# A change to a kernel

A Trainium2 kernel in Tile. Each change is traced through the code before it is run; then its result is given, and at the end why.

## The inputs

From the reference program:

~~~python
D_MODEL = 1024
BATCH = 1
SEQ = 256
DEPTH = 1
N_HEADS = 8
HEAD_DIM = 64
ATTN_WIDTH = N_HEADS * HEAD_DIM
MOBA_BLOCK = 256
MOBA_TOPK = 3
Q_CHUNK = 64
ROPE_THETA = 500000.0
ROT_DIM = HEAD_DIM // 4
CONV_GROUPS = 8
CONV_WIDTH = 512
CONV_K = 3
D_FF = 2816
FFN_CONV_K = 3
GATE_WIDTH = 2 * D_MODEL
IN_WIDTH = 3 * ATTN_WIDTH + 3 * CONV_WIDTH + GATE_WIDTH
DEEPNORM_ALPHA = (2.0 * DEPTH) ** 0.25
DEEPNORM_BETA = (8.0 * DEPTH) ** -0.25
LN_EPS = 1e-5
kernel_name = "hybrid_moba_shortconv_convffn_deepnorm"
_drawn_inputs = setup_inputs
def setup_inputs(seed: int = 0) -> dict:
    key = jax.random.key(seed)
    ks = jax.random.split(key, 16)
    f32 = jnp.float32
    nrm = lambda k, shape, s: jax.random.normal(k, shape, f32) * s
    return {
        "x": jax.random.normal(ks[0], (BATCH, SEQ, D_MODEL), f32),
        "positions": jnp.broadcast_to(jnp.arange(SEQ, dtype=jnp.int32), (BATCH, SEQ)),
        "w_in": nrm(ks[1], (DEPTH, D_MODEL, IN_WIDTH), D_MODEL ** -0.5),
        "b_gate": nrm(ks[2], (DEPTH, GATE_WIDTH), 0.1),
        "w_attn_out": nrm(ks[3], (DEPTH, ATTN_WIDTH, D_MODEL), ATTN_WIDTH ** -0.5),
        "conv_w_mix": nrm(ks[4], (DEPTH, CONV_K, CONV_WIDTH), CONV_K ** -0.5),
        "w_conv_out": nrm(ks[5], (DEPTH, CONV_WIDTH, D_MODEL), CONV_WIDTH ** -0.5),
        "w_o": nrm(ks[6], (DEPTH, D_MODEL, D_MODEL), DEEPNORM_BETA * D_MODEL ** -0.5),
        "ln1_g": 1.0 + nrm(ks[7], (DEPTH, D_MODEL), 0.02),
        "ln1_b": nrm(ks[8], (DEPTH, D_MODEL), 0.02),
        "w_up": nrm(ks[9], (DEPTH, D_MODEL, 2 * D_FF), D_MODEL ** -0.5),
        "conv_w_ffn": nrm(ks[10], (DEPTH, FFN_CONV_K, 2 * D_FF), FFN_CONV_K ** -0.5),
        "w_down": nrm(ks[11], (DEPTH, D_FF, D_MODEL), DEEPNORM_BETA * D_FF ** -0.5),
        "ln2_g": 1.0 + nrm(ks[12], (DEPTH, D_MODEL), 0.02),
        "ln2_b": nrm(ks[13], (DEPTH, D_MODEL), 0.02),
    }
def setup_inputs(seed=0):
    import zlib
    import numpy as np
    out = dict(_drawn_inputs(seed))
    spreads = {}
    factors = {'b_gate': 5.188, 'ln1_g': 2.749, 'ln1_b': 2.867, 'ln2_g': 2.891, 'ln2_b': 2.747}
    for name, (base, spread) in spreads.items():
        noise = np.random.default_rng([zlib.crc32(name.encode()), seed]).standard_normal(out[name].shape)
        drawn = base * np.exp(spread * noise) if base else spread * noise
        out[name] = __import__('jax').numpy.asarray(drawn.astype(out[name].dtype))
    for name, factor in factors.items():
        out[name] = (out[name] * factor).astype(out[name].dtype)
    return out
~~~

## The kernel

This version passes the check below. Parts that the changes do not touch are left out, as marked.

~~~python
import math
from contextlib import ExitStack
import concourse.bass as bass
import concourse.tile as tile
from concourse import mybir
from concourse._compat import with_exitstack
F32 = mybir.dt.float32
F32R = mybir.dt.float32r
BF16 = mybir.dt.bfloat16
I32 = mybir.dt.int32
AF = mybir.ActivationFunctionType
ALU = mybir.AluOpType
P = 128
S = 256
D = 1024
KT = D // P
H = 8
HD = 64
AW = 512
CW = 512
DFF = 2816
NP = DFF // P
ALPHA = 2.0 ** 0.25
EPS = 1e-5
SCALE = 1.0 / math.sqrt(HD)
NEG = -1e30
INV_FREQ = [1.0, 0.1939227432012558, 0.03760603070259094, 0.007292664609849453,
            0.0014142135623842478, 0.00027424818836152554, 5.318295734468848e-05,
            1.0313385246263351e-05]
TWO_PI = 6.283185307179586
PI_LO = 3.1415925
MAGIC = 12582912.0
def two_pi_parts(n, bits):
    parts, rest = [], TWO_PI
    for _ in range(n):
        e = math.floor(math.log2(rest))
        q = 2.0 ** (e - bits + 1)
        c = math.floor(rest / q) * q
        parts.append(c)
        rest -= c
    parts.append(rest)
    return parts
CHUNK = 1024
PIECES = {c: (0, 512, 1024) for c in (1, 3, 5)}
OFF_V, OFF_B, OFF_C, OFF_H, OFF_G = 2 * AW, 3 * AW, 3 * AW + CW, 3 * AW + 2 * CW, 3 * AW + 3 * CW
TAIL = 8
GATES = ((0, 0), (1, 0), (0, 1), (1, 1))
GROUPS = NP // 2
def ffn_order():
    order = []
    for c in range(1, GROUPS):
        order.append(("u", c))
        if c in DOWN_AFTER:
            order.append(("d", DOWN_AFTER.index(c)))
    done = sum(kind == "d" for kind, _ in order)
    return order + [("d", d) for d in range(done, GROUPS)]
DOWN_AFTER = (3, 5, 7, 9)
FFN_ORDER = ffn_order()
def plan():
    chunks, units, first = [], [], {}
    def chunk(*us):
        for k, n, blocks in us:
            assert k * n in (S, CHUNK)
            chunks.append([len(units)])
            units.append((len(units), 0, k, n, blocks))
    def mark(name):
        first[name] = len(units)
    def cols(w, c0):
        chunk(*[(8, P, [(w, 0, 8, c0 + u * P, c0 + (u + 1) * P)]) for u in range(2)])
    def rows(w, k):
        chunk(*[(1, D, [(w, k + u, k + u + 1, 0, D)]) for u in range(2)])
    mark("qk")
    for k in range(KT):
        chunk((1, S, [("xT", k, k + 1, 0, S)]), (2, 512, [("w_in", k, k + 1, 0, 1024)]))
    def wide(w, c0):
        for half in range(2):
            chunk(*[(2, 512, [(w, k, k + 2, c0, c0 + 512)]) for k in (4 * half, 4 * half + 2)])
# ... lines 78 to 90 left out
    for kind, c in [("u", 0)] + FFN_ORDER:
# ... lines 92 to 95 left out
        for half in range(2):
            chunk(*[(2, 512, [("w_up", k, k + 1, c0, c0 + 256)
                              for k in (4 * half + 2 * u, 4 * half + 2 * u + 1)
                              for c0 in (256 * c, DFF + 256 * c)]) for u in range(2)])
    return chunks, units, first
def transfers(chunks, units):
    out, at = [], 0
    for c, us in enumerate(chunks):
        end = units[us[-1]][1] + units[us[-1]][2] * units[us[-1]][3]
        cuts = PIECES.get(c, (0, end))
        assert cuts[-1] == end
        out.append([])
        for a, b in zip(cuts, cuts[1:]):
            out[c].append((a, b, at))
            at += P * (b - a)
    return out
@with_exitstack
def layer_kernel(ctx: ExitStack, tc: tile.TileContext, x, wpack, cpack, b_gate, ln1_g, ln1_b, ln2_g, ln2_b, out):
    nc = tc.nc
    cst = ctx.enter_context(tc.tile_pool(name="cst", bufs=1))
    big = ctx.enter_context(tc.tile_pool(name="big", bufs=1))
    wp = ctx.enter_context(tc.tile_pool(name="wp", bufs=1))
    tmp = ctx.enter_context(tc.tile_pool(name="tmp", bufs=1))
    psum = ctx.enter_context(tc.tile_pool(name="psum", bufs=4, space=bass.MemoryType.PSUM))
    single = ExitStack()
    ps_pool = single.enter_context(tc.tile_pool(name="ps", bufs=4, space=bass.MemoryType.PSUM))
    ctx.enter_context(tc.manual_schedule())
    def acc_bank(name):
        return psum.tile([P, 512], F32, tag="acc", name=name)
    def ps_bank(name):
        return ps_pool.tile([P, 512], F32, tag="ps", name=name)
    def scratch(shape, name, bufs=None, tag="scr"):
        return tmp.tile(shape, F32, tag=tag, name=name, bufs=bufs or 5)
    RAW_BUFS, HL_BUFS, PR_BUFS = 6, 9, 4
    TURN = nc.sync
    chunks, plan_units, U = plan()
    blocks = transfers(chunks, plan_units)
    units = [dict(chunk=c, off=off, shape=(k, n), h=None, l=None) for c, off, k, n, _ in plan_units]
    raws = []
    TN = {}
    HOMES = {U["wo"]: ("xT", 0, 2), U["wo"] + 1: ("xT", 1, 2), U["u", 0] + 3: ("e8", 0, 1)}
    def issue_dma(c):
        while len(raws) <= c and len(raws) < len(chunks):
            i = len(raws)
            if i < U[OFF_B] and i % 2 == 0:
                t = scratch([P, S], f"x{i // 2}")
            else:
                t = wp.tile([P, CHUNK], F32, tag="raw", name=f"raw{i}", bufs=RAW_BUFS)
            raws.append(t)
            for a, b, off in blocks[i]:
                nc.sync.dma_start(t[:, a:b], wpack[off:off + P * (b - a)].rearrange("(p n) -> p n", p=P))
    def order_for(u):
        c = u + RAW_BUFS - 1
        issue_dma(max(c, min(2 * c - u, U[OFF_B] - 1)) if u < U[OFF_B] else c)
    def alloc(u, part, tag):
        k, n = units[u]["shape"]
        home = HOMES.get(u)
        if home:
            tag, i, count = home
            if (tag, "w") not in TN:
                TN[tag, "w"] = big.tile([P, 2 * count, CHUNK], F32R, tag=tag, name=f"w_{tag}")
            units[u][part] = TN[tag, "w"][:, 2 * i + (part == "l")].rearrange("p (k n) -> p k n", k=k)
            return
        t = wp.tile([P, CHUNK + 2], F32R, tag=tag, name=f"{tag}{u}", bufs=HL_BUFS)
        units[u][part] = t[:, 0:k * n].rearrange("p (k n) -> p k n", k=k)
        units[u]["+" + part] = t
    def split_start(u):
        order_for(u)
        alloc(u, "h", "wh")
        alloc(u, "l", "wl")
    SUMS = {u: (e + 2 * (d - GROUPS)) % TAIL for d in range(GROUPS - TAIL // 2, GROUPS) for e in range(2) for u in [U["d", d] + e]}
    def split_h(u):
        order_for(u)
        alloc(u, "h", "wh")
        nc.scalar.activation(units[u]["h"], raw_of(u), AF.Copy)
        if u in SUMS:
            j = SUMS[u]
            nc.scalar.activation(scratch([P, 512], f"sum{j}"), raw_of(u)[:, 0, 512:1024], AF.Copy,
                                 accum_out=rowsum[:, j:j + 1])
    def split_l(u):
        alloc(u, "l", "wl")
        nc.vector.tensor_tensor(units[u]["l"], raw_of(u), units[u]["h"].bitcast(F32), op=ALU.subtract)
        if u in SUMS:
            j = SUMS[u]
            h, l = (units[u]["+" + part][:, CHUNK:CHUNK + 2] for part in "hl")
            both = rowsum[:, j:j + 1].to_broadcast([P, 2])
            nc.gpsimd.tensor_copy(h, both)
            nc.gpsimd.tensor_tensor(l, both, h.bitcast(F32), op=ALU.subtract)
    def raw_of(u):
        un = units[u]
        k, n = un["shape"]
        return raws[un["chunk"]][:, un["off"]:un["off"] + k * n].rearrange("p (k n) -> p k n", k=k)
    def split_part(u, k0, k1, eng=None):
        un = units[u]
        hl_split(un["h"][:, k0:k1], un["l"][:, k0:k1], raw_of(u)[:, k0:k1], eng)
    def split(u, eng=None):
        if u < len(units) and units[u]["h"] is None:
            split_start(u)
            split_part(u, 0, units[u]["shape"][0], eng)
    def hl_split(h, l, src, eng=None):
        nc.scalar.activation(h, src, AF.Copy)
        (eng or nc.vector).tensor_tensor(l, src, h.bitcast(F32), op=ALU.subtract)
    ones = nc.const_aps.tensor(1.0, [P, P], BF16)
    ident = cst.tile([P, P], F32, name="ident")
    nc.gpsimd.memset(ident, 0.0)
    nc.gpsimd.affine_select(out=ident, in_=ident, compare_op=ALU.not_equal, fill=1.0, base=0,
                            pattern=[[-1, P]], channel_multiplier=1)
    issue_dma(3)
    warm = ps_bank("warm")
    def warm_up(n):
        for i in range(n):
            nc.tensor.matmul(warm[:, 0:P], ones, ones, start=True, stop=True)
    warm_up(34)
    mask = tmp.tile([P, 512], F32, tag="gb", name="mask", bufs=2)
    nc.gpsimd.memset(mask[:, 0:384], 0.0)
    nc.gpsimd.affine_select(out=mask[:, 256:384], in_=mask[:, 256:384], compare_op=ALU.is_ge, fill=NEG, base=0,
                            pattern=[[-1, P]], channel_multiplier=1)
    nc.gpsimd.affine_select(out=mask[:, 0:128], in_=mask[:, 0:128], compare_op=ALU.is_ge, fill=NEG, base=0,
                            pattern=[[-1, P]], channel_multiplier=1)
    MASK = [mask[:, 0:128], mask[:, 128:384]]
    PCOL = [slice(0, 128), slice(128, 384)]
    neghalf = cst.tile([P, 1], F32, name="neghalf")
    nc.gpsimd.memset(neghalf, -0.5)
    neghalf2 = cst.tile([P, 1], F32, name="neghalf2")
    rowsum = cst.tile([P, TAIL + 2], F32, name="rowsum")
    mean = cst.tile([P, 4], F32, name="mean")
    invf = cst.tile([P, 8], F32, name="invf")
    for i, f in enumerate(INV_FREQ):
        nc.gpsimd.memset(invf[:, i:i + 1], f)
    consts = cst.tile([P, 146], F32, name="consts")
    posi = consts[:, 144:146].bitcast(I32)
    xT = big.tile([P, KT, 2, S], F32R, tag="xT", name="xT")
    xh, xl = xT[:, :, 0], xT[:, :, 1]
    def w_ffn(tap, j):
        return consts[:, tap * 44 + j:tap * 44 + j + 1]
    def w_mix(tap, j):
        return consts[:, 132 + tap * 4 + j:133 + tap * 4 + j]
    cs = cst.tile([P, 2, 2, 8], F32, name="cs")
    RT = {}
    def rope_tables(step):
        if step == 0:
            posf = cst.tile([P, 2], F32, name="posf")
            nc.vector.tensor_copy(posf, posi)
            RT["a"] = taps[0][:, 0, 1:17].rearrange("p (t f) -> p t f", t=2)
            nc.vector.tensor_tensor(RT["a"], posf[:, :, None].to_broadcast([P, 2, 8]),
                                    invf[:, None, :].to_broadcast([P, 2, 8]), op=ALU.mult)
            RT["n"], RT["r"] = (taps[0][:, 0, c:c + 32].rearrange("p (i t f) -> p i t f", i=2, t=2) for c in (17, 49))
        ang, n, r = RT["a"], RT["n"], RT["r"]
        parts = two_pi_parts(6, 4)
        if step == 0:
            for f, ph in ((0, 0.25), (1, 0.0)):
                nc.vector.tensor_scalar(n[:, f], ang, 1.0 / TWO_PI, ph, op0=ALU.mult, op1=ALU.add)
            nc.vector.tensor_scalar(n, n, MAGIC, MAGIC, op0=ALU.add, op1=ALU.subtract)
        elif step == 1:
            for f in range(2):
                nc.vector.scalar_tensor_tensor(r[:, f], n[:, f], -parts[0], ang, op0=ALU.mult, op1=ALU.add)
            for c in parts[1:3]:
                nc.vector.scalar_tensor_tensor(r, n, -c, r, op0=ALU.mult, op1=ALU.add)
        else:
            for c in parts[3:]:
                nc.vector.scalar_tensor_tensor(r, n, -c, r, op0=ALU.mult, op1=ALU.add)
            nc.vector.tensor_scalar(r[:, 0], r[:, 0], math.pi / 2, None, op0=ALU.add)
            nc.vector.tensor_scalar(r, r, PI_LO, -PI_LO, op0=ALU.min, op1=ALU.max)
            nc.scalar.activation(cs, r, AF.Sin)
    def mm3(o, ah, al, bh, bl, start, stop):
        nc.tensor.matmul(o, ah, bh, start=start, stop=False)
        nc.tensor.matmul(o, ah, bl, start=False, stop=False)
        nc.tensor.matmul(o, al, bh, start=False, stop=stop)
    def unit_rows(u, k0, banks, ah, al, first, last, ts=(0, 1)):
        un = units[u]
        nk = un["shape"][0]
        for t in ts:
            for k in range(nk):
                mm3(banks[t], ah[:, k0 + k, t * P:(t + 1) * P], al[:, k0 + k, t * P:(t + 1) * P],
                    un["h"][:, k, :], un["l"][:, k, :], first and k == 0, last and k == nk - 1)
    def unit_cols(u, o, bh, bl, n0=0):
        un = units[u]
        nk = un["shape"][0]
        for k in range(nk):
            wh, wl = un["h"][:, k, n0:n0 + P], un["l"][:, k, n0:n0 + P]
            nc.tensor.matmul(o, wh, bh[:, k, :], start=k == 0, stop=False)
            nc.tensor.matmul(o, wh, bl[:, k, :], start=False, stop=False)
            nc.tensor.matmul(o, wl, bh[:, k, :], start=False, stop=k == nk - 1)
    def unit_cols_wide(u, bank, b):
        un = units[u]
        nk = un["h"].shape[1]
        for k in range(nk):
            nc.tensor.matmul(bank, un["h"][:, k, :], b[:, k].rearrange("p a s -> p (a s)"), start=k == 0, stop=False)
        for k in range(nk):
            nc.tensor.matmul(bank[:, 0:S], un["l"][:, k, :], b[:, k, 0], start=False, stop=k == nk - 1)
    LA = 4
    cur = {"u": 0}
    def ahead(u):
        for v in range(cur["u"], u + LA + 1):
            split(v)
        cur["u"] = max(cur["u"], u + LA + 1)
    QUADS = P // 32
    turned = ctx.enter_context(tc.tile_pool(name="turned", bufs=2, space=bass.MemoryType.DRAM))
    taps = [cst.tile([P, 2, S + 1], F32, name=f"tap{r}") for r in range(2)]
    second = tmp.tile([P, S + 1], F32, tag="z", name="second", bufs=1)
    for tap in taps:
        nc.gpsimd.memset(tap[:, :, 0:1], 0.0)
    nc.gpsimd.memset(second[:, 0:1], 0.0)
    def rows_of(x):
        return x.rearrange("p (b i) -> p b i", i=32)
    def turn512(out, rows):
        nc.vector.transpose(out.rearrange("p q g i -> p g q i"), rows.rearrange("p (g q j) -> p g q j", g=4, j=32))
    qk = big.tile([P, 2, 2, AW], F32, tag="rows", name="qk")
    qks = big.tile([P, 2, QUADS, 2, 4, 32], F32, tag="x", name="qks")
    qkT = big.tile([P, 2, KT, S], F32R, tag="b16", name="qkT")
    vpt = big.tile([P, 3584], F32R, tag="c16", name="vpt")
    vp = vpt[:, 0:2048].rearrange("p (t g e d) -> p t g e d", t=2, g=4, e=4)
    PT = [vpt[:, 2048:3584].rearrange("p (a j n) -> p a j n", a=2, j=2)]
    aT = big.tile([P, 2, 4, S], F32R, tag="d8", name="aT")
    yT = big.tile([P, 2, 4, S], F32R, tag="e8", name="yT")
    def rope(t):
        xv = qk[:, t].rearrange("p a (h d) -> p (a h) d", d=HD)[:, :, 0:16].rearrange("p h (i f) -> p h i f", i=2)
        a = scratch([P, 16, 2, 8], f"ra{t}")
        b = scratch([P, 16, 2, 8], f"rb{t}")
        co = cs[:, 0, t][:, None, None, :].to_broadcast([P, 16, 2, 8])
        si = cs[:, 1, t][:, None, None, :].to_broadcast([P, 16, 2, 8])
        nc.vector.tensor_tensor(a, xv, co, op=ALU.mult)
        nc.vector.tensor_tensor(b, xv, si, op=ALU.mult)
        nc.vector.tensor_tensor(xv[:, :, 0, :], a[:, :, 0, :], b[:, :, 1, :], op=ALU.subtract)
        nc.vector.tensor_tensor(xv[:, :, 1, :], a[:, :, 1, :], b[:, :, 0, :], op=ALU.add)
    def qk_turn(t):
        for a in range(2):
            turn512(qks[:, t, :, a], qk[:, t, a])
    def qk_write(t):
        if t == 0:
            TN["qkd"] = turned.tile([P, 2, QUADS, 256], F32, tag="qk", name="qkd", bufs=1)
        for b in range(QUADS):
            nc.sync.dma_start(TN["qkd"].rearrange("(q j) t b r -> j t b q r", q=QUADS)[:, t, b],
                              qks[32 * b:32 * b + 32, t].rearrange("j q a g i -> j q (a g i)"))
    def qk_read():
        land = TN["qkl"] = big.tile([P, 2, QUADS, KT, 32], F32, tag="rows", name="qkl")
        nc.sync.dma_start(land.rearrange("p t b f i -> p (t b f i)"), TN["qkd"].rearrange("p t b r -> p (t b r)"))
    def qkl(n):
        return TN["qkl"].rearrange("p t b f i -> p f (t b) i")[:, 2 * n:2 * n + 2]
    def qk_part(a, n):
        return qkT[:, a, 2 * n:2 * n + 2, :].rearrange("p f (b i) -> p f b i", i=32)
    def qk_high(n):
        nc.scalar.activation(qk_part(0, n), qkl(n), AF.Copy)
    def qk_low(n):
        nc.vector.tensor_tensor(qk_part(1, n), qkl(n), qk_part(0, n).bitcast(F32), op=ALU.subtract)
    SB, SM, PR = {}, {}, {}
    def scores(ps):
        for p in ps:
            SB[p] = [ps_bank(f"s{p}_{j}") for j in range(2)]
        for p in ps:
            for t in range(2):
                n = (t + 1) * P
                for a, b in ((0, 0), (0, 1), (1, 0)):
                    for j in range(2):
                        hs = slice(j * HD, (j + 1) * HD)
                        nc.tensor.matmul(SB[p][j][:, t * 256:t * 256 + n], qkT[hs, a, p, t * P:(t + 1) * P],
                                         qkT[hs, b, 4 + p, 0:n], start=a + b == 0, stop=a == 1)
    def masked(p, t):
        if t == 0:
            SM[p] = (scratch([P, 2, 384], f"sm{p}", tag="pr", bufs=PR_BUFS),
                     tmp.tile([P, 16], F32, tag="st", name=f"st{p}", bufs=4))
        sm, st = SM[p]
        for j in range(2):
            nc.vector.tensor_tensor_reduce(
                out=sm[:, j, PCOL[t]], in0=SB[p][j][:, t * 256:t * 256 + P * (t + 1)], in1=MASK[t], scale=SCALE,
                scalar=-3.0e38, op0=ALU.add, op1=ALU.max, accum_out=st[:, 2 * t + j:2 * t + j + 1])
        if t == 1:
            nc.vector.tensor_scalar(st[:, 4:8], st[:, 0:4], -1.0, None, op0=ALU.mult)
    def exps(p):
        sm, st = SM[p]
        for t in range(2):
            for j in range(2):
                i = 2 * t + j
                nc.scalar.activation(sm[:, j, PCOL[t]], sm[:, j, PCOL[t]], AF.Exp, bias=st[:, 4 + i:5 + i],
                                     accum_out=st[:, 8 + i:9 + i])
        PR[p] = (sm, st)
    def normalize(p):
        pr, st = PR[p]
        for t in range(2):
            for j in range(2):
                i = 2 * t + j
                nc.scalar.activation(pr[:, j, PCOL[t]], pr[:, j, PCOL[t]], AF.Copy, scale=st[:, 12 + i:13 + i])
    def inverse(p):
        st = PR[p][1]
        nc.vector.reciprocal(st[:, 12:16], st[:, 8:12])
    def probs_turn(p):
        pr = PR[p][0]
        stg = scratch([P, QUADS, 6, 32], f"ps{p}", tag="ps", bufs=2)
        nc.vector.transpose(stg.rearrange("p q m i -> p m q i"),
                            pr.rearrange("p j n -> p (j n)").rearrange("p (m q i) -> p m q i", q=QUADS, i=32))
        TN["ps", p] = stg
    def probs_write(p):
        d = turned.tile([P, QUADS, 192], F32, tag="pt", name=f"pd{p}")
        TN["pd", p] = d
        nc.sync.dma_start(d, TN.pop(("ps", p)).rearrange("p q m i -> p q (m i)"))
    def probs_read(p):
        land = PR.pop(p)[0].rearrange("p j n -> p (j n)").rearrange("p (b m i) -> p b m i", b=QUADS, i=32)
        d = TN.pop(("pd", p))
        for q in range(QUADS):
            nc.sync.dma_start(land[32 * q:32 * q + 32].rearrange("j b m i -> j b (m i)"),
                              d.rearrange("(b j) q r -> j b q r", b=QUADS)[:, :, q])
        TN["pl", p] = land.rearrange("p b m i -> p m b i")
    def probs_part(p, a):
        return PT[p % 3][:, a].rearrange("p j (m b i) -> p (j m) b i", m=3, i=32)
    def probs_high(p):
        if 0 < p < 3:
            PT.append(big.tile([P, 2, 2, 384], F32R, tag=("x", "rows")[p - 1], name=f"PT{p}"))
        nc.scalar.activation(probs_part(p, 0), TN["pl", p], AF.Copy)
    def probs_low(p):
        nc.vector.tensor_tensor(probs_part(p, 1), TN.pop(("pl", p)), probs_part(p, 0).bitcast(F32), op=ALU.subtract)
    def attend(p):
        PR[p, "o"] = [ps_bank(f"av{p}_{j}") for j in range(2)]
        for j in range(2):
            b = PR[p, "o"][j]
            v = [vp[:, t, p, 2 * j:2 * j + 2].rearrange("p e d -> p (e d)") for t in range(2)]
            nc.tensor.matmul(b.rearrange("p (a q) -> p a q", a=2), v[0], PT[p % 3][:, :, j, 0:256], start=True, stop=False)
            nc.tensor.matmul(b.rearrange("p (a q) -> p a q", a=2)[:, :, 128:256], v[1], PT[p % 3][:, :, j, 256:384],
                             start=False, stop=True)
    def attend_act(p):
        PR[p, "c"] = scratch([P, 2, S], f"ac{p}")
        for j in range(2):
            hs, ls = slice(j * HD, (j + 1) * HD), slice((1 - j) * HD, (2 - j) * HD)
            nc.scalar.activation(PR[p, "c"][hs, 0], PR[p, "o"][j][hs, S:2 * S], AF.Copy)
            nc.scalar.activation(PR[p, "c"][hs, 1], PR[p, "o"][j][ls, 0:S], AF.Copy)
    def attend_dve(p):
        c = PR[p, "c"]
        for j in range(2):
            hs = slice(j * HD, (j + 1) * HD)
            nc.vector.tensor_tensor(c[hs, 0], PR[p, "o"][j][hs, 0:S], c[hs, 0], op=ALU.add)
        nc.gpsimd.tensor_tensor(c[:, 0], c[:, 0], c[:, 1], op=ALU.add)
    def attend_high(p):
        nc.scalar.activation(aT[:, 0, p, :], PR[p, "c"][:, 0], AF.Copy)
    def attend_low(p):
        nc.vector.tensor_tensor(aT[:, 1, p, :], PR.pop((p, "c"))[:, 0], aT[:, 0, p, :].bitcast(F32), op=ALU.subtract)
    tasks, ended, pending = [], {}, []
    QK_LATE = 3
    def task(name, needs, act=None, dve=None, cost=0.0, pe=None):
        tasks.append((name, needs, act, dve, cost, pe))
# ... lines 434 to 459 left out
    def evac_rows(i, banks):
        for t in range(2):
            nc.scalar.activation(qk[:, t, i, :], banks[t], AF.Copy)
    def v_high(t):
        nc.scalar.activation(vp[:, t, :, 0:4:3], GB["v"][t].rearrange("p (g e d) -> p g e d", g=4, e=2), AF.Copy)
    def v_low(t):
        nc.vector.tensor_tensor(vp[:, t, :, 1:3], GB["v"][t].rearrange("p (g e d) -> p g e d", g=4, e=2),
                                vp[:, t, :, 0:4:3].bitcast(F32), op=ALU.subtract)
    C0 = U[OFF_B]
    def x_split(k):
        hl_split(xh[:, k, :], xl[:, k, :], raws[2 * k])
    def qk_split(k):
        if k < KT:
            x_split(k)
            u = U["qk"] + 2 * k + 1
            if k < 3:
                split_start(u)
                split_part(u, 0, 1)
                split_part(u, 1, 2)
            split(u)
    banks = [[acc_bank(f"{m}{t}") for t in range(2)] for m in "qk"]
    def qk_passes(k, m, ts, ps):
        un = units[U["qk"] + 2 * k + 1]
        wh, wl = un["h"][:, m, :], un["l"][:, m, :]
        for t in ts:
            for p in ps:
                nc.tensor.matmul(banks[m][t], (xl if p == 2 else xh)[:, k, t * P:(t + 1) * P], wl if p == 1 else wh,
                                 start=k == 0 and p == 0, stop=k == KT - 1 and p == 2)
# ... lines 488 to 511 left out
    CB = {}
    def conv_h_act():
        CB["h"] = [scratch([P, CW], f"ch{t}") for t in range(2)]
        for t in range(2):
            nc.scalar.activation(CB["h"][t], GB["h"][t], AF.Copy)
    def conv_z(t):
        z = CB["h"][t]
        nc.vector.tensor_tensor(z, GB["c"][t], z, op=ALU.mult)
        turn512(CB["s"][:, 0, t], z)
    def conv_b(t):
        if t == 0:
            CB["s"] = big.tile([P, 2, 2, QUADS, 4, 32], F32, tag="x", name="convs")
        turn512(CB["s"][:, 1, t], GB["b"][t])
    def conv_write(n):
        d = turned.tile([2, P, 512], F32, tag="cv", name=f"cvd{n}")
        CB["d", n] = d
        nc.sync.dma_start(d.rearrange("t p n -> p t n"), CB["s"][:, n].rearrange("p t q g i -> p t (q g i)"))
    def conv_read(n):
        if n == 1:
            CB["l"] = big.tile([P, 2, 2 * QUADS, 4, 32], F32, tag="rows", name="convl")
        dv = CB.pop(("d", n)).rearrange("t (b j) (q r) -> j (t b) q r", b=QUADS, q=QUADS)
        for q in range(QUADS):
            nc.sync.dma_start(CB["l"][32 * q:32 * q + 32, n].rearrange("j b g i -> j b (g i)"), dv[:, :, q])
    def mix_act(g):
        nc.scalar.activation(rows_of(taps[g % 2][:, 0, 1:S + 1]), CB["l"][:, 0, :, g], AF.Copy, scale=w_mix(0, g))
    def mix_dve(g):
        z, sec = CB["l"][:, 0, :, g], second
        nc.vector.scalar_tensor_tensor(rows_of(sec[:, 1:S + 1]), z, w_mix(1, g), rows_of(taps[g % 2][:, 0, 0:S]),
                                       op0=ALU.mult, op1=ALU.add)
        nc.vector.scalar_tensor_tensor(z, z, w_mix(2, g), rows_of(sec[:, 0:S]), op0=ALU.mult, op1=ALU.add)
    def mix_pool(g):
        z = CB["l"][:, 0, :, g]
        nc.gpsimd.tensor_tensor(z, z, CB["l"][:, 1, :, g], op=ALU.mult)
    def mix_high(h):
        nc.scalar.activation(yT[:, 0, 2 * h:2 * h + 2].rearrange("p g (b i) -> p g b i", i=32),
                             CB["l"][:, 0].rearrange("p b g i -> p g b i")[:, 2 * h:2 * h + 2], AF.Copy)
    def mix_low(h):
        part = [yT[:, a, 2 * h:2 * h + 2].rearrange("p g (b i) -> p g b i", i=32) for a in range(2)]
        nc.vector.tensor_tensor(part[1], CB["l"][:, 0].rearrange("p b g i -> p g b i")[:, 2 * h:2 * h + 2],
                                part[0].bitcast(F32), op=ALU.subtract)
    GB = {}
    gates = None
    def gate_bias(i):
        branch, half = GATES[i]
        GB["b", i] = tmp.tile([P, 512], F32, tag="gb", name=f"gb{i}", bufs=2)
        nc.sync.dma_start(GB["b", i], bass.AP(tensor=b_gate.tensor, offset=b_gate.offset + branch * D + half * 512,
                                              ap=[[0, P], [1, 512]]))
    def gate_dve(i, t):
        nc.vector.tensor_tensor(gates[:, i, t], GB["g", i][t], GB["b", i], op=ALU.add)
    def gate_act(i, t):
        nc.scalar.activation(gates[:, i, t], gates[:, i, t], AF.Sigmoid)
    def rope_turn(t):
        rope(t)
        qk_turn(t)
        qk_write(t)
    MX = {}
    def mix_conv(t, n):
        g = gates[:, 2 * n + 1, t]
        nc.vector.tensor_tensor(g, g, GB["co", t, n], op=ALU.mult)
    def mix_attn(t, n):
        g, c = gates[:, 2 * n, t], gates[:, 2 * n + 1, t]
        nc.vector.tensor_tensor(g, g, GB["ao", t, n], op=ALU.mult)
    def mix_add(t, n):
        g, c = gates[:, 2 * n, t], gates[:, 2 * n + 1, t]
        (nc.vector if t and n else nc.gpsimd).tensor_tensor(g, g, c, op=ALU.add)
    def mix_turn(t, n):
        g = gates[:, 2 * n, t]
        MX["s", t, n] = scratch([P, QUADS, 4, 32], f"ms{t}{n}")
        turn512(MX["s", t, n], g)
    def mix_write(t, n):
        MX["d", t, n] = turned.tile([P, 512], F32, tag="mx", name=f"md{t}{n}")
        nc.sync.dma_start(MX["d", t, n], MX.pop(("s", t, n)).rearrange("p q g i -> p (q g i)"))
    def mix_read(t, n):
        land = MX["l", t, n] = scratch([P, QUADS, 4, 32], f"ml{t}{n}")
        d = MX.pop(("d", t, n)).rearrange("(b j) (q r) -> j b q r", b=QUADS, q=QUADS)
        for q in range(QUADS):
            nc.sync.dma_start(land[32 * q:32 * q + 32].rearrange("j b g i -> j b (g i)"), d[:, :, q])
    def mT_part(a, t, n):
        return mT[:, a, 4 * n:4 * n + 4, t * P:(t + 1) * P].rearrange("p g (b i) -> p g b i", i=32)
    def mixed(t, n):
        nc.scalar.activation(mT_part(0, t, n), MX["l", t, n].rearrange("p b g i -> p g b i"), AF.Copy)
        nc.vector.tensor_tensor(mT_part(1, t, n), MX.pop(("l", t, n)).rearrange("p b g i -> p g b i"),
                                mT_part(0, t, n).bitcast(F32), op=ALU.subtract)
    def load_ln1(c, i):
        TN["ln1", c, i] = scratch([P, 512], f"ln1{c}{i}", tag="pr", bufs=PR_BUFS)
        g = (ln1_g, ln1_b)[i]
        nc.gpsimd.dma_start(TN["ln1", c, i], bass.AP(tensor=g.tensor, offset=g.offset + 512 * c, ap=[[0, P], [1, 512]]))
    def load_x(t):
        if t == 0:
            TN["x"] = big.tile([P, 2, D], F32, tag="x", name="xr")
        nc.sync.dma_start(TN["x"][:, t], x[0, t * P:(t + 1) * P])
    LATE = dict(cy=((0, 1), (4, 6)), ay=((2, 3), (5, 7)), ma=((2, 3), (5, 7)), mt=((3, 4), (6, 7)), mw=((4, 5), (7, 8)),
                mr=((5, 6), (8, 9)))
    def late_task(name, early, late=None):
        for t in range(2):
            for n in range(2):
                gate = [(("gg", 2 * n + (name == "cy"), t), 0)] if name in ("cy", "ay") else []
                task((name, t, n), [(("late", LATE[name][t][n]), 0)] + gate, early and (lambda t=t, n=n: early(t, n)),
                     late and (lambda t=t, n=n: late(t, n)))
# ... lines 611 to 670 left out
    def mid_ahead(k):
        la = LA + max(0, min(2, (k - 8) // 4))
        while done["h"] < min(k + la + 2, MID):
            split_h(C0 + done["h"])
            done["h"] += 1
        while done["l"] < min(k + la + 1, MID):
            split_l(C0 + done["l"])
            done["l"] += 1
    def mid_slot(k, budget=1.6):
        step(k, budget, mid_ahead)
    ended["start"] = 0
    MID = U["co", 0] + 8 - C0
# ... lines 683 to 690 left out
    gates = big.tile([P, 4, 2, 512], F32, tag="b16", name="gates")
# ... lines 692 to 700 left out
    mT = big.tile([P, 2, KT, S], F32R, tag="c16", name="mT")
    Y0 = U["co", 0] - C0
    SPLITS = {2: (9,), 3: (10,), 4: (11,), 5: (12, 13), 6: (14,), 7: (15,), 8: (16, 17), 9: (18, 19), 10: (20,)}
    def late_ahead(k):
        mid_ahead(k)
        for j in SPLITS.get(k - Y0, ()):
            split_h(U["co", 0] - 1 + j)
        for j in SPLITS.get(k - Y0, ()):
            split_l(U["co", 0] - 1 + j)
    def late_slot(k):
        ended["late", k - Y0] = k
        step(k, 9, late_ahead)
# ... lines 713 to 716 left out
    OUTPUTS = [(nm, 0, n) for nm in ("co", "ao") for n in range(2)] + [(nm, 1, n) for n in range(2) for nm in ("co", "ao")]
    for nm, t, n in OUTPUTS:
        src = yT if nm == "co" else aT
        bank = GB[nm, t, n] = (acc_bank if nm == "co" else ps_bank)(f"{nm}{t}{n}")
        for c in range(2):
            unit_rows(U[nm, n] + c, 2 * c, {t: bank}, src[:, 0], src[:, 1], c == 0, c == 1, ts=(t,))
# ... lines 723 to 725 left out
    def norm_stats(r, stats, pieces):
        mv = tmp.tile([P, 4], F32, tag="mv", name="mv", bufs=4)
        nc.vector.bn_aggr(mv[:, 0:2], stats[:, 0:pieces, :])
        nc.gpsimd.tensor_tensor(mv[:, 3:4], mv[:, 1:2], neghalf, op=ALU.pow)
        return mv
    def norm_apply(o, r, mv, g, b):
        nc.vector.scalar_tensor_tensor(o, r, mv[:, 0:1], g, op0=ALU.subtract, op1=ALU.mult)
        nc.vector.scalar_tensor_tensor(o, o, mv[:, 3:4], b, op0=ALU.mult, op1=ALU.add)
    def norm_second(r, mv, ln, cs):
        nc.vector.scalar_tensor_tensor(r[:, cs], r[:, cs], mv[:, 3:4], ln[:, 1, cs], op0=ALU.mult, op1=ALU.add)
    def norm_first(r, mv, ln, cs):
        nc.vector.scalar_tensor_tensor(r[:, cs], r[:, cs], mv[:, 0:1], ln[:, 0, cs], op0=ALU.subtract, op1=ALU.mult)
    x1 = big.tile([P, 2, D], F32, tag="d8", name="x1")
    x1T = big.tile([P, KT, 2, S], F32R, tag="xT", name="x1T")
    def residual(t, nh, bank, res, r, stats, piece, c0, c1):
        nc.vector.scalar_tensor_tensor(r[:, c0:c1], res[:, t, c0:c1], ALPHA, bank[:, c0 - nh * 512:c1 - nh * 512],
                                       op0=ALU.mult, op1=ALU.add)
        nc.vector.bn_stats(stats[:, piece, :], r[:, c0:c1])
        if piece == 0:
            nc.vector.tensor_scalar(stats[:, 0, 2:3], stats[:, 0, 2:3], EPS * D, None, op0=ALU.add)
    def norm1(t, r, stats):
        mv = norm_stats(r, stats, 2)
        for c in range(2):
            cc = slice(c * 512, (c + 1) * 512)
            norm_apply(x1[:, t, cc], r[:, cc], mv, TN["ln1", c, 0], TN["ln1", c, 1])
    def wo_rows(ks, t, banks, nhs=(0, 1)):
        for ps in ((0, 1), (2,)):
            for k in ks:
                un = units[U["wo"] + k]
                for nh in nhs:
                    for p in ps:
                        nc.tensor.matmul(banks[nh], mT[:, p // 2, k, t * P:(t + 1) * P],
                                         un["hl"[p % 2]][:, 0, nh * 512:(nh + 1) * 512],
                                         start=k == 0 and p == 0, stop=k == 7 and p == 2)
    xr = TN["x"]
    r1 = [xr[:, t] for t in range(2)]
    st1 = [tmp.tile([P, 4, 6], F32, tag="stats", name=f"stats{t}", bufs=2) for t in range(2)]
# ... lines 763 to 773 left out
    for c in range(2):
        wo_rows((2 * c, 2 * c + 1), 1, banks)
        if c == 0:
            split(U["u", 0] + 1)
            split(U["u", 0] + 2)
        else:
            split(U["u", 0] + 3)
        step(k, 9, lambda k: None)
        k += 1
    step(k, 9, lambda k: None)
    assert not tasks, [t[0] for t in tasks]
    wo_rows(range(4, 8), 1, banks, (0,))
    def x1_transpose(t, cs=(0, 1)):
        for c in cs:
            b = ps_bank(f"x1t{t}{c}")
            for j in range(4):
                nc.tensor.transpose(b[:, j * P:(j + 1) * P], x1[:, t, (4 * c + j) * P:(4 * c + j + 1) * P], ident)
            hl_split(x1T[:, 4 * c:4 * c + 4, 0, t * P:(t + 1) * P], x1T[:, 4 * c:4 * c + 4, 1, t * P:(t + 1) * P],
                     b.rearrange("p (j t) -> p j t", j=4))
    def load_ln2():
        TN["ln2"] = big.tile([P, 2, D], F32, tag="e8", name="ln2")
        for i, g in enumerate((ln2_g, ln2_b)):
            nc.gpsimd.dma_start(TN["ln2"][:, i, :], bass.AP(tensor=g.tensor, offset=g.offset, ap=[[0, P], [1, D]]))
    FT = {}
    def f_tile(i):
        g = i // 8
        if g not in FT:
            FT[g] = big.tile([P, 8, 2, S], F32R, tag=("b16", "c16", "b16")[g], name=f"f{g}")
        return FT[g][:, i % 8]
    stg = big.tile([P, 2, 2, QUADS, 4, 32], F32, tag="rows", name="stg")
    uts = big.tile([P, 2, 2 * QUADS, 4, 32], F32, tag="x", name="uts")
    UT, FF, DR, reads = {}, {}, {}, {}
    def exchange(c):
        d = turned.tile([2, P, 512], F32, tag="u", name=f"ud{c}")
        UT[c] = uts[:, c % 2]
        DR[c] = d
        TURN.dma_start(d.rearrange("t p n -> p t n"), stg[:, c % 2].rearrange("p t q g i -> p t (q g i)"))
    def collect(c):
        dv = DR.pop(c).rearrange("t (b j) (q r) -> j (t b) q r", b=QUADS, q=QUADS)
        for q in range(QUADS):
            TURN.dma_start(UT[c][32 * q:32 * q + 32].rearrange("j b g i -> j b (g i)"), dv[:, :, q])
    def unit_of(i, a):
        return UT[i // 2][:, :, 2 * a + i % 2, :]
    def conv_act(i, a):
        j = a * NP + i
        nc.scalar.activation(rows_of(taps[i % 2][:, a, 1:S + 1]), unit_of(i, a), AF.Copy, scale=w_ffn(0, j))
    def conv_dve(i, a):
        j = a * NP + i
        first, sec = taps[i % 2][:, a], second
        if a == 0:
            FF["c", i] = scratch([P, 2, S], f"fc{i}", tag="pr", bufs=PR_BUFS)
        nc.vector.scalar_tensor_tensor(rows_of(sec[:, 1:S + 1]), unit_of(i, a), w_ffn(1, j), rows_of(first[:, 0:S]),
                                       op0=ALU.mult, op1=ALU.add)
        nc.vector.scalar_tensor_tensor(rows_of(FF["c", i][:, a]), unit_of(i, a), w_ffn(2, j), rows_of(sec[:, 0:S]),
                                       op0=ALU.mult, op1=ALU.add)
    def glu_act(i):
        FF["s", i] = scratch([P, S], f"fs{i}")
        nc.scalar.activation(FF["s", i], FF["c", i][:, 0], AF.Silu)
    def glu_dve(i):
        FF["f", i] = scratch([P, S], f"ff{i}")
        nc.gpsimd.tensor_tensor(FF["f", i], FF.pop(("s", i)), FF.pop(("c", i))[:, 1], op=ALU.mult)
    def high_act(i):
        nc.scalar.activation(f_tile(i)[:, 0, :], FF["f", i], AF.Copy)
    def low_dve(i):
        ft = f_tile(i)
        nc.vector.tensor_tensor(ft[:, 1, :], FF.pop(("f", i)), ft[:, 0, :].bitcast(F32), op=ALU.subtract)
    def take(k, budget):
        out, used = [], set()
        for item in list(pending):
            if budget > 0 and item[0] <= k and item[1] not in used:
                used.add(item[1])
                out.append(item)
                pending.remove(item)
                budget -= item[2]
        return out
    def release(c, at):
        for e in range(2):
            i = 2 * c + e
            for a in range(2):
                pending.append((at, i, 1.0, lambda i=i, a=a: conv_act(i, a), lambda i=i, a=a: conv_dve(i, a)))
            pending.append((at, i, 0.45, lambda i=i: glu_act(i), lambda i=i: glu_dve(i)))
            pending.append((at, i, 0.45, lambda i=i: high_act(i), lambda i=i: low_dve(i)))
# ... lines 856 to 862 left out
    def up0_rows(t):
        bank = acc_bank("up0_1") if t else ps_bank("up0_0")
        for c in range(4):
            if t == 0 and c == 3:
                x1_transpose(1, (0,))
            unit_rows(u0 + c, 2 * c, {t: bank}, x1T[:, :, 0], x1T[:, :, 1], c == 0, c == 3, ts=(t,))
        return bank
    b0 = up0_rows(0)
    x1_transpose(1, (1,))
# ... lines 872 to 877 left out
    exchange(0)
    reads[0] = 0
    release(0, 4)
    single.close()
    pairs = ctx.enter_context(tc.tile_pool(name="pairs", bufs=2, space=bass.MemoryType.PSUM))
    def ps_pair(name):
        return pairs.tile([P, 2, 512], F32, tag="pair", name=name)
    dacc = [[acc_bank(f"d{t}{nh}") for nh in range(2)] for t in range(2)]
    def down(i, ts=(0, 1), nhs=(0, 1)):
        un = units[U["d", i // 2] + i % 2]
        ft = f_tile(i)
        for t in ts:
            for nh in nhs:
                mm3(dacc[t][nh], ft[:, 0, t * P:(t + 1) * P], ft[:, 1, t * P:(t + 1) * P],
                    un["h"][:, 0, nh * 512:(nh + 1) * 512], un["l"][:, 0, nh * 512:(nh + 1) * 512],
                    i == 0, i == NP - 1 or (t == 1 and nh == 1 and i == NP - TAIL - 1))
    def down_part(i, bank, c):
        un = units[U["d", i // 2] + i % 2]
        n = 256 + 2 * (c == 3)
        fh, fl = (f_tile(i)[:, a, P:2 * P] for a in range(2))
        wh, wl = (un["+" + part][:, c * 256:c * 256 + n] for part in "hl")
        for a, b in ((fh, wh), (fh, wl), (fl, wh)):
            nc.tensor.matmul(bank[:, 0:n], a, b, start=False, stop=i == NP - 1 and a is fl, skip_group_check=True)
    seq = []
    for kind, c in FFN_ORDER:
        if kind == "u":
            seq += [("u", (c, h), U["u", c] + h) for h in range(4)]
        else:
            seq += [("d" if 2 * c < NP - TAIL else "t", 2 * c + e, U["d", c] + e) for e in range(2)]
    done = {"h": cur["u"] - seq[0][2], "l": cur["u"] - seq[0][2]}
    def slot(k, budget=1.5):
        if k in reads:
            collect(reads.pop(k))
        items = take(k, budget)
        for item in items:
            item[3]()
        la = LA if k < 20 else LA + 1
        while done["h"] < min(len(seq), k + la + 2):
            split_h(seq[done["h"]][2])
# ... lines 917 to 923 left out
    for k, (kind, i, u) in enumerate(seq[:tail_from]):
        if k == 2:
            load_ln2()
        if kind == "u":
# ... lines 928 to 931 left out
            if h == 3:
# ... lines 933 to 936 left out
                release(c, k + 5)
        else:
            down(i)
        slot(k, 0.5 if kind == "u" and i[1] == 3 else 1.5)
    ln2 = TN["ln2"]
    last = {}
    def finish(t):
        r = x1[:, t]
        stats = tmp.tile([P, 4, 6], F32, tag="stats", name=f"rstats{t}", bufs=2)
        if t == 0:
            for k in range(TAIL):
                down(NP - TAIL + k, (t,))
                slot(tail_from + k, 2.0)
            assert not pending
            for c in range(2, 4):
                last[c] = ps_pair(f"e{c}")[:, 0]
                nc.vector.scalar_tensor_tensor(last[c][:, 0:256], x1[:, 1, c * 256:c * 256 + 256], ALPHA,
                                               dacc[1][1][:, c * 256 - 512:c * 256 - 256], op0=ALU.mult, op1=ALU.add)
                nc.scalar.activation(scratch([P, 256], f"half{c}"), last[c][:, 0:256], AF.Copy,
                                     accum_out=rowsum[:, TAIL + c - 2:TAIL + c - 1])
            nc.vector.tensor_tensor(last[3][:, 256:258], rowsum[:, TAIL:TAIL + 1].to_broadcast([P, 2]),
                                    rowsum[:, TAIL + 1:TAIL + 2].to_broadcast([P, 2]), op=ALU.add)
            for nh in range(2):
                residual(t, nh, dacc[t][nh], x1, r, stats, nh, nh * 512, nh * 512 + 512)
        else:
            for i in range(NP - TAIL, NP):
                down(i, (t,), (0,))
            for c in range(2):
                residual(t, 0, dacc[t][0], x1, r, stats, c, c * 256, c * 256 + 256)
            nc.vector.bn_aggr(mean[:, 0:2], stats[:, 0:2, :])
            nc.vector.tensor_scalar(mean[:, 2:3], mean[:, 0:1], 0.5, None, op0=ALU.mult)
            for c in (3, 2):
                cc = slice(c * 256, c * 256 + 256)
                for i in range(NP - TAIL, NP):
                    down_part(i, last[c], c)
                if c == 3:
                    nc.vector.scalar_tensor_tensor(mean[:, 3:4], last[3][:, 256:257], 1.0 / D, mean[:, 2:3], op0=ALU.mult, op1=ALU.add)
                    norm_first(r, mean[:, 3:4], ln2, slice(0, 512))
                    nc.vector.scalar_tensor_tensor(r[:, cc], last[c][:, 0:256], mean[:, 3:4], ln2[:, 0, cc], op0=ALU.subtract, op1=ALU.mult)
                nc.vector.bn_stats(stats[:, c, :], last[c][:, 0:256])
        mv = norm_stats(r, stats, 2 if t == 0 else 4)
        if t == 0:
            for c in range(2):
                cc = slice(c * 512, (c + 1) * 512)
                norm_apply(r[:, cc], r[:, cc], mv, ln2[:, 0, cc], ln2[:, 1, cc])
                nc.sync.dma_start(out[0, t * P:(t + 1) * P, cc], r[:, cc])
            return
        nc.vector.scalar_tensor_tensor(r[:, 512:768], last[2][:, 0:256], mean[:, 3:4], ln2[:, 0, 512:768],
                                       op0=ALU.subtract, op1=ALU.mult)
        for cc, queue in ((slice(0, 640), nc.sync), (slice(640, D), nc.scalar)):
            norm_second(r, mv, ln2, cc)
            queue.dma_start(out[0, t * P:(t + 1) * P, cc], r[:, cc])
    for t in range(2):
        finish(t)
_INS = ['x', 'b_gate', 'ln1_g', 'ln1_b', 'ln2_g', 'ln2_b']
def packed(inputs):
    import numpy as np
    f = {k: np.asarray(v) for k, v in inputs.items()}
    mats = dict(xT=f["x"][0].T, w_in=f["w_in"][0], ao=f["w_attn_out"][0], co=f["w_conv_out"][0], w_o=f["w_o"][0],
                w_up=f["w_up"][0], w_dn=f["w_down"][0])
    chunks, units, _ = plan()
    rows = np.zeros((len(chunks), P, CHUNK), np.float32)
    for c, off, k, n, blocks in units:
        for w, k0, k1, c0, c1 in blocks:
            m = (k1 - k0) * (c1 - c0)
            rows[c, :, off:off + m] = mats[w][k0 * P:k1 * P, c0:c1].reshape(k1 - k0, P, c1 - c0).transpose(1, 0, 2).reshape(P, m)
            off += m
    wpack = np.concatenate([rows[c, :, a:b].ravel() for c, cuts in enumerate(transfers(chunks, units)) for a, b, _ in cuts])
    cpack = np.concatenate([f["conv_w_ffn"][0].reshape(3, 2 * NP, P).transpose(2, 0, 1).reshape(P, 6 * NP),
                            f["conv_w_mix"][0].reshape(3, 4, P).transpose(2, 0, 1).reshape(P, 12),
                            f["positions"][0].astype(np.int32).reshape(2, P).T.copy().view(np.float32)], axis=1)
    return dict(wpack=wpack, cpack=np.ascontiguousarray(cpack))
def kernel(**inputs):
    import numpy as np
# ... lines 1011 to 1014 left out
    for name, a in {**{n: np.ascontiguousarray(inputs[n]) for n in _INS}, **packed(inputs)}.items():
        arrays[f"in_{name}"] = a
        aps[name] = nc.dram_tensor(f"in_{name}", a.shape, mybir.dt.from_np(a.dtype), kind="ExternalInput").ap()
    o = nc.dram_tensor("out_0", (1, S, D), F32, kind="ExternalOutput").ap()
    with tile.TileContext(nc) as tc:
        layer_kernel(tc, *(aps[n] for n in ("x", "wpack", "cpack", "b_gate", "ln1_g", "ln1_b", "ln2_g", "ln2_b")), o)
    r = run_bass_kernel_spmd(nc, [arrays], core_ids=[0])
    return r.results[0]["out_0"]
~~~

## The check

Each version is built for the chip and then run in the instruction-level simulator with its race detector on. The run must end, and the outputs must be finite and agree with the reference within bounds. A version can fail by a data race, a semaphore race, a deadlock, NaN or inf, wrong values, a read of memory that it has not written, or a refusal by the build. The simulator fills memory that was never written with NaN and refuses most reads of bytes that still belong to an earlier tile. Tile gives a tile its slot at its first write; tiles of one tag take their slots in the order in which the code first writes them, while other ready work may be reordered; a deadlock over slots is found when the kernel is built.

## Change 1, to the kernel above

~~~diff
--- before.py
+++ after.py
@@ -156,31 +156,44 @@
                 TN[tag, "w"] = big.tile([P, 2 * count, CHUNK], F32R, tag=tag, name=f"w_{tag}")
             units[u][part] = TN[tag, "w"][:, 2 * i + (part == "l")].rearrange("p (k n) -> p k n", k=k)
             return
-        t = wp.tile([P, CHUNK + 2], F32R, tag=tag, name=f"{tag}{u}", bufs=HL_BUFS)
-        units[u][part] = t[:, 0:k * n].rearrange("p (k n) -> p k n", k=k)
-        units[u]["+" + part] = t
+        units[u][part] = wp.tile([P, k, n], F32R, tag=tag, name=f"{tag}{u}", bufs=HL_BUFS)
+        if u in SUMS:
+            units[u]["+" + part] = ends_home(SUMS[u], part)
+    SUMS = {U["d", GROUPS - TAIL // 2] + j: j for j in range(TAIL)}
+    def ends_home(j, part):
+        if j == 0:
+            return tmp.tile([P, 512], F32R, tag="gb", name=f"end{part}", bufs=2)[:, 0:258]
+        if "ends" not in TN:
+            TN["ends"] = big.tile([P, TAIL - 1, 2, 272], F32R, tag="xT", name="ends")
+        return TN["ends"][:, j - 1, int(part == "l"), 0:258]
     def split_start(u):
         order_for(u)
         alloc(u, "h", "wh")
         alloc(u, "l", "wl")
-    SUMS = {u: (e + 2 * (d - GROUPS)) % TAIL for d in range(GROUPS - TAIL // 2, GROUPS) for e in range(2) for u in [U["d", d] + e]}
     def split_h(u):
         order_for(u)
         alloc(u, "h", "wh")
-        nc.scalar.activation(units[u]["h"], raw_of(u), AF.Copy)
-        if u in SUMS:
-            j = SUMS[u]
-            nc.scalar.activation(scratch([P, 512], f"sum{j}"), raw_of(u)[:, 0, 512:1024], AF.Copy,
-                                 accum_out=rowsum[:, j:j + 1])
+        if u not in SUMS:
+            nc.scalar.activation(units[u]["h"], raw_of(u), AF.Copy)
+            return
+        j = SUMS[u]
+        raw, h, end = raw_of(u)[:, 0], units[u]["h"][:, 0], units[u]["+h"]
+        nc.scalar.activation(h[:, 0:768], raw[:, 0:768], AF.Copy)
+        nc.scalar.activation(end[:, 0:256], raw[:, 768:1024], AF.Copy)
+        nc.scalar.activation(scratch([P, 512], f"sum{j}"), raw[:, 512:1024], AF.Copy, accum_out=sums[:, j:j + 1])
     def split_l(u):
         alloc(u, "l", "wl")
-        nc.vector.tensor_tensor(units[u]["l"], raw_of(u), units[u]["h"].bitcast(F32), op=ALU.subtract)
-        if u in SUMS:
-            j = SUMS[u]
-            h, l = (units[u]["+" + part][:, CHUNK:CHUNK + 2] for part in "hl")
-            both = rowsum[:, j:j + 1].to_broadcast([P, 2])
-            nc.gpsimd.tensor_copy(h, both)
-            nc.gpsimd.tensor_tensor(l, both, h.bitcast(F32), op=ALU.subtract)
+        if u not in SUMS:
+            nc.vector.tensor_tensor(units[u]["l"], raw_of(u), units[u]["h"].bitcast(F32), op=ALU.subtract)
+            return
+        j = SUMS[u]
+        raw, h, l = raw_of(u)[:, 0], units[u]["h"][:, 0], units[u]["l"][:, 0]
+        eh, el = units[u]["+h"], units[u]["+l"]
+        nc.vector.tensor_tensor(l[:, 0:768], raw[:, 0:768], h[:, 0:768].bitcast(F32), op=ALU.subtract)
+        nc.vector.tensor_tensor(el[:, 0:256], raw[:, 768:1024], eh[:, 0:256].bitcast(F32), op=ALU.subtract)
+        both = sums[:, j:j + 1].to_broadcast([P, 2])
+        nc.gpsimd.tensor_copy(eh[:, 256:258], both)
+        nc.gpsimd.tensor_tensor(el[:, 256:258], both, eh[:, 256:258].bitcast(F32), op=ALU.subtract)
     def raw_of(u):
         un = units[u]
         k, n = un["shape"]
@@ -196,6 +209,8 @@
         nc.scalar.activation(h, src, AF.Copy)
         (eng or nc.vector).tensor_tensor(l, src, h.bitcast(F32), op=ALU.subtract)
     ones = nc.const_aps.tensor(1.0, [P, P], BF16)
+    sums = cst.tile([P, 64], F32, name="sums")
+    mean = sums[:, TAIL + 2:TAIL + 6]
     ident = cst.tile([P, P], F32, name="ident")
     nc.gpsimd.memset(ident, 0.0)
     nc.gpsimd.affine_select(out=ident, in_=ident, compare_op=ALU.not_equal, fill=1.0, base=0,
@@ -217,8 +232,6 @@
     neghalf = cst.tile([P, 1], F32, name="neghalf")
     nc.gpsimd.memset(neghalf, -0.5)
     neghalf2 = cst.tile([P, 1], F32, name="neghalf2")
-    rowsum = cst.tile([P, TAIL + 2], F32, name="rowsum")
-    mean = cst.tile([P, 4], F32, name="mean")
     invf = cst.tile([P, 8], F32, name="invf")
     for i, f in enumerate(INV_FREQ):
         nc.gpsimd.memset(invf[:, i:i + 1], f)
@@ -236,10 +249,11 @@
         if step == 0:
             posf = cst.tile([P, 2], F32, name="posf")
             nc.vector.tensor_copy(posf, posi)
-            RT["a"] = taps[0][:, 0, 1:17].rearrange("p (t f) -> p t f", t=2)
+            RT["a"] = cst.tile([P, 2, 8], F32, name="ang")
             nc.vector.tensor_tensor(RT["a"], posf[:, :, None].to_broadcast([P, 2, 8]),
                                     invf[:, None, :].to_broadcast([P, 2, 8]), op=ALU.mult)
-            RT["n"], RT["r"] = (taps[0][:, 0, c:c + 32].rearrange("p (i t f) -> p i t f", i=2, t=2) for c in (17, 49))
+            RT["n"] = cst.tile([P, 2, 2, 8], F32, name="nrev")
+            RT["r"] = cst.tile([P, 2, 2, 8], F32, name="rrem")
         ang, n, r = RT["a"], RT["n"], RT["r"]
         parts = two_pi_parts(6, 4)
         if step == 0:
@@ -893,9 +907,9 @@
                     i == 0, i == NP - 1 or (t == 1 and nh == 1 and i == NP - TAIL - 1))
     def down_part(i, bank, c):
         un = units[U["d", i // 2] + i % 2]
-        n = 256 + 2 * (c == 3)
         fh, fl = (f_tile(i)[:, a, P:2 * P] for a in range(2))
-        wh, wl = (un["+" + part][:, c * 256:c * 256 + n] for part in "hl")
+        n = 258 if c == 3 else 256
+        wh, wl = (un["+" + part] if c == 3 else un[part][:, 0, c * 256:(c + 1) * 256] for part in "hl")
         for a, b in ((fh, wh), (fh, wl), (fl, wh)):
             nc.tensor.matmul(bank[:, 0:n], a, b, start=False, stop=i == NP - 1 and a is fl, skip_group_check=True)
     seq = []
@@ -953,9 +967,9 @@
                 nc.vector.scalar_tensor_tensor(last[c][:, 0:256], x1[:, 1, c * 256:c * 256 + 256], ALPHA,
                                                dacc[1][1][:, c * 256 - 512:c * 256 - 256], op0=ALU.mult, op1=ALU.add)
                 nc.scalar.activation(scratch([P, 256], f"half{c}"), last[c][:, 0:256], AF.Copy,
-                                     accum_out=rowsum[:, TAIL + c - 2:TAIL + c - 1])
-            nc.vector.tensor_tensor(last[3][:, 256:258], rowsum[:, TAIL:TAIL + 1].to_broadcast([P, 2]),
-                                    rowsum[:, TAIL + 1:TAIL + 2].to_broadcast([P, 2]), op=ALU.add)
+                                     accum_out=sums[:, TAIL + c - 2:TAIL + c - 1])
+            nc.vector.tensor_tensor(last[3][:, 256:258], sums[:, TAIL:TAIL + 1].to_broadcast([P, 2]),
+                                    sums[:, TAIL + 1:TAIL + 2].to_broadcast([P, 2]), op=ALU.add)
             for nh in range(2):
                 residual(t, nh, dacc[t][nh], x1, r, stats, nh, nh * 512, nh * 512 + 512)
         else:
@@ -969,11 +983,11 @@
                 cc = slice(c * 256, c * 256 + 256)
                 for i in range(NP - TAIL, NP):
                     down_part(i, last[c], c)
+                nc.vector.bn_stats(stats[:, c, :], last[c][:, 0:256])
                 if c == 3:
                     nc.vector.scalar_tensor_tensor(mean[:, 3:4], last[3][:, 256:257], 1.0 / D, mean[:, 2:3], op0=ALU.mult, op1=ALU.add)
                     norm_first(r, mean[:, 3:4], ln2, slice(0, 512))
                     nc.vector.scalar_tensor_tensor(r[:, cc], last[c][:, 0:256], mean[:, 3:4], ln2[:, 0, cc], op0=ALU.subtract, op1=ALU.mult)
-                nc.vector.bn_stats(stats[:, c, :], last[c][:, 0:256])
         mv = norm_stats(r, stats, 2 if t == 0 else 4)
         if t == 0:
             for c in range(2):
~~~

### Trace

1. The hunks, in the diff's order.
 - `alloc`: `wp` tiles of tags "wh"/"wl" become `[P, k, n]` (were `[P, CHUNK + 2]`). Units in `SUMS` also get `units[u]["+" + part]` from `ends_home`: tag "gb" for j=0, a slice of `ends` (tag "xT") for j=1..7. `SUMS` is rebuilt.
 - `split_h`: a `SUMS` unit writes `h[:, 0:768]`, `end[:, 0:256]` and a sum column.
 - `split_l`: the same ranges for the low part, then columns 256:258 of the ends.
 - `sums` `[P, 64]` replaces `rowsum` and `mean`; `mean` is columns 10:14.
 - `rope_tables`: three `cst` tiles replace regions of `taps[0]`.
 - `down_part`: c==3 reads the end tiles, c==2 reads `un[part]`.
 - `finish`: `rowsum` becomes `sums`; `bn_stats` moves ahead of the `c == 3` block.

2. `SUMS`. `GROUPS` = 11 and `TAIL` = 8, so the base is `U["d", 7]`, plus j = 0..7. The old dict gave d=7, e=0: (0 + 2·(−4)) % 8 = 0, and d=10, e=1: (1 − 2) % 8 = 7. The new dict needs d7..d10 to be consecutive units. `ffn_order` gives u1 u2 u3 d0 u4 u5 d1 u6 u7 d2 u8 u9 d3 u10 and then d4..d10. The body of the plan loop for "d" is partly left out, but `seq` uses `U["d", c] + e` for e in 0, 1 and `rows` makes two units per call, so d7..d10 cover eight consecutive units if nothing is put between them. On that reading unit j holds row block i = 14 + j, as before.

3. Names and call order. `alloc` uses `SUMS` and `ends_home`, which are bound in the enclosing function before the first call of `alloc`. `sums` is bound before `finish` and before any call of `split_h`. The `HOMES` units (`wo`, `wo`+1, `U["u", 0] + 3`) return early and are not in `SUMS`.

4. Space. A 4104-byte row of "wh"/"wl" pads to 4128 and is now 4096: 18 slots give back 576 bytes. `cst` adds 256 + 64 + 128 + 128 = 576 and drops 64 + 32 = 96, a net 480. `ends` has 7·2·272·4 = 15232 bytes against 16384 for `xT`. "gb" keeps 2048. The total does not grow.

5. Does `ends` take the "xT" slot while `x1T` is still needed? The tag has one buffer, written in the order `xT`, `w_xT`, `x1T`, `ends`. In `seq`, the ten "u" groups give 40 entries and d0..d3 give 8, so u10 sits at 44..47, d4..d6 at 48..53 and d7 at 54, 55. Unit j=1 is entry 55. `split_h` goes up to k + la + 2 with la = 5 for k ≥ 20, so entry 55 is split in slot k = 49, after the up matmuls of entry 47 were issued. The wait of the Scalar engine is on matmuls whose operands were split earlier, so no cycle shows.

6. "gb" for `endh` and `endl`. The earlier users are `mask` and the four gate biases, all read before the FFN. Two buffers hold both ends. That reuse is ordered by Tile's releases.

7. Who writes the columns of a `SUMS` unit's `units[u]["h"]`? The only writer in the new `split_h` is `nc.scalar.activation(h[:, 0:768], raw[:, 0:768], AF.Copy)`. The last quarter goes elsewhere: `nc.scalar.activation(end[:, 0:256], raw[:, 768:1024], AF.Copy)`. In `split_l` the low part is likewise `l[:, 0:768]` and `el[:, 0:256]`. Columns 768:1024 of the "wh" and "wl" tiles of d7..d10 therefore have no writer in the printed lines. Any split elsewhere would be `split`, which returns when `h` is set and is not called on these units in the printed FFN part.

8. Who reads those columns? `down_part` with c==2 reads `un[part][:, 0, 512:768]`, which is written, and with c==3 reads `un["+" + part]`, 258 wide, which is written in full (0:256 and 256:258). Then there is `down`, which the diff leaves alone. `finish(0)` runs `for k in range(TAIL): down(NP - TAIL + k, (t,))` with the default `nhs=(0, 1)`. For k=0 that is i=14, `un = units[U["d", 7] + 0]`. At nh=0 the moving operand is `un["h"][:, 0, 0:512]`, written. At nh=1 it is `un["h"][:, 0, 512:1024]`, of which 512:768 is written and 768:1024 is not.

9. Does any redirect cover t=0? `mm3(dacc[t][nh], ..., un["h"][:, 0, nh * 512:(nh + 1) * 512], un["l"][:, 0, nh * 512:(nh + 1) * 512], ...)` has none: it goes to the wh/wl tile and never to `"+h"`. The middle trip i=18 and the last trip i=21 read the same range. For t=1 the nh=1 half is avoided, because `finish(1)` calls `down(i, (t,), (0,))` and `down_part` for the rest. So t=0, nh=1 is the uncovered reader, on all eight tail units, high and low parts.

10. What lies in those 256 columns? The "wh" tag has 9 buffers, and by unit d7 every slot has been used many times by earlier weights of 1024 columns. The slot's bytes at 768:1024 still belong to the earlier tile, and the new tile has not written them. The check's rule is that such a read is refused. Were the bytes taken as data, `dacc[0][1]` would add old weights into output columns 768:1024 and give wrong values; the refusal comes at the read itself, before any value is compared.

11. The rest, briefly. The rope tiles: `ang`, `nrev` and `rrem` are written before they are read within steps 0 and 1, and `taps[0]` columns 1:S+1 are written by `mix_act` before `mix_dve` reads them. `mean[:, 0:2]` is written by `bn_aggr`, `mean[:, 2:3]` by the following scaling, and `mean[:, 3:4]` in the c==3 trip before c==2 and the later scaled line use it. The moved `bn_stats(stats[:, c, :], last[c][:, 0:256])` reads the PSUM bank after the same matmuls, on the Vector engine as before.

12. The new GpSimd operands `eh[:, 256:258]`, `el[:, 256:258]` and `sums` are all SBUF tiles; the Trainium skill's PSUM page bars GpSimd from PSUM, and none of these is in PSUM. In the added line `nc.scalar.activation(end[:, 0:256], ...)` both operands are SBUF and 4-byte typed.

13. Weighing. The one fault found is in `down` at t=0, nh=1 for i = 14..21, where columns 768:1024 of the "wh" and "wl" tiles are read without a write. It does not depend on the schedule, since no instruction writes those bytes for the new tile. Nothing found in the build ranks ahead of it: the space shrinks and the slot orders close. The forecast is a refused read of bytes that still hold another tile's data, in the first tail matmul with nh=1.

Verdict before the run: it reads memory that it has not written, or goes out of bounds (chance of passing: 3 in 100).

### Result

The version read memory that it had not written, or went out of bounds.

~~~text
RuntimeError: Attempt to read data for sbuf tensor wh122_3068 (id: 494) accessed memory that's potentially conflicting with
  - wh113_2847 (line 159, id: 456)
~~~

## Trying a fix

Steps 8 to 10 found this fault. wh122 is likely the high tile of unit d7, i=14; wh113, allocated at line 159, sits 9 units earlier, matching HL_BUFS = 9. `down` must take columns 768:1024 from the end tiles, in the low part too, which keeps the narrower tiles.

~~~diff
--- before.py
+++ after.py
@@ -903,7 +903,12 @@
         for t in ts:
             for nh in nhs:
-                mm3(dacc[t][nh], ft[:, 0, t * P:(t + 1) * P], ft[:, 1, t * P:(t + 1) * P],
-                    un["h"][:, 0, nh * 512:(nh + 1) * 512], un["l"][:, 0, nh * 512:(nh + 1) * 512],
-                    i == 0, i == NP - 1 or (t == 1 and nh == 1 and i == NP - TAIL - 1))
+                n = 256 if nh == 1 and "+h" in un else 512
+                stop = i == NP - 1 or (t == 1 and nh == 1 and i == NP - TAIL - 1)
+                mm3(dacc[t][nh][:, 0:n], ft[:, 0, t * P:(t + 1) * P], ft[:, 1, t * P:(t + 1) * P],
+                    un["h"][:, 0, nh * 512:nh * 512 + n], un["l"][:, 0, nh * 512:nh * 512 + n],
+                    i == 0, stop and n == 512)
+                if n == 256:
+                    mm3(dacc[t][nh][:, 256:512], ft[:, 0, t * P:(t + 1) * P], ft[:, 1, t * P:(t + 1) * P],
+                        un["+h"][:, 0:256], un["+l"][:, 0:256], False, stop)
     def down_part(i, bank, c):
         un = units[U["d", i // 2] + i % 2]
~~~

For all eight tail units the nh=1 half now reads 512:768 from the weight tiles and 0:256 of the ends, all written. No space is added. The new risk is a 512-wide group continued in two 256-wide parts: neither restarts it and only the second stops it, a form `attend` already uses. The earlier reads of `ends` and "gb" should fit the slot orders; a fault hidden behind the refused read remains possible. Chance of passing: 88 in 100.

The patched version passed the check.

The run confirms that the refused read is gone and that the split 512-wide group is accepted; it was not run on a chip. The patch cures the fault and keeps the whole change, at the price of 24 more matmuls. Writing the full tiles in `split_h` and `split_l` would be another place to mend. "likely the high tile of unit d7" rests on left-out plan lines. "a form `attend` already uses" is inexact: there one sub-range continues the group.

## Why change 1 failed

The check refuses most reads of bytes that still belong to an earlier tile, this matmul operand's among them, and a new tile owns only what it has written. Before the change one activation in `split_h` and one subtraction in `split_l` wrote each tail tile over all 1024 columns, which protected the nh=1 read in `down`.

Harm on a chip (not run) follows from the code: the matmul would multiply the f block by an older unit's weights, so columns 768:1024 of the down product for rows 0 to 127 would be wrong, and the layer norm's mean and variance over each row would carry the error to the row's other columns.

The trace in hindsight. Steps 7 to 10 decided it, and they hold.

Step 11 is inexact on `mean[:, 3:4]`: the c==2 trip does not read it. Its readers are the two lines after its write in the `c == 3` block and the line on `r[:, 512:768]` after the loop; all of them follow the write.

Step 2 rested on the left-out plan lines for the "d" units, and step 5 on a partly left-out `slot`. The refused read came in the run, so the build had already accepted the space and the "gb" and "xT" slot orders of steps 4 to 6; the patched version keeps those parts and passed.

To carry over. When a change redirects part of a tile's columns to another buffer, list every reader of the old tile, including unchanged functions with default arguments, and check that each column range it reads still has a writer.
